# A change to a kernel

A Trainium2 kernel in raw Bass. Each change is traced through the code before it is run; then its result is given, and at the end why.

## The inputs

From the reference program:

~~~python
D_MODEL = 1024
BATCH = 1
SEQ = 1024
DEPTH = 2
DEC_BATCH = 8
DEC_SEQ = 1
PAST_LEN = 1024
PAGE_SIZE = 128
N_A_LAYERS = DEPTH // 2
N_B_LAYERS = DEPTH - N_A_LAYERS
D_RNN = D_MODEL
LRU_HEADS = 8
LRU_BLOCK = D_RNN // LRU_HEADS
LRU_CONV_W = 4
LRU_C = 8.0
N_HEADS = 16
HEAD_DIM = 64
N_KV_HEADS = 4
GROUP = N_HEADS // N_KV_HEADS
Q_WIDTH = N_HEADS * HEAD_DIM
L_CMP = 32
D_CMP = 16
CMP_HIDDEN = 128
L_SEL = 64
TOP_N = 8
WINDOW = 512
Q_BLOCK = 128
ROT_DIM = HEAD_DIM // 4
ROPE_THETA = 500000.0
N_KV_SLOTS = 4
D_FF = 3 * D_MODEL
FFN_CONV_W = 3
N_MOD = 6
EPS = 1e-6
NEG_INF = -1e30
FORCED_SCORE = 1e6
kernel_name = 'hawk_nsa_yoco_decode_step'
~~~

The reference program's inputs, by name, type and shape:

~~~text
x_prompt: float32 [1, 1024, 1024]
x_sample: float32 [8, 1, 1024]
c_prompt: float32 [1, 1024]
c_sample: float32 [8, 1024]
cache_nsa_kv: float32 [80, 128, 4, 4, 64]
page_table: int32 [8, 8]
state_nsa_win: float32 [8, 512, 2, 4, 64]
state_lru_h: float32 [1, 8, 1024]
state_lru_conv: float32 [1, 8, 3, 1024]
state_ffn_conv: float32 [2, 8, 2, 6144]
w_mod: float32 [2, 1024, 6144]
b_mod: float32 [2, 6144]
g_norm: float32 [2, 4, 1024]
w_lru_in: float32 [1, 1024, 2048]
b_lru_in: float32 [1, 2048]
w_lru_conv: float32 [1, 4, 1024]
b_lru_conv: float32 [1, 1024]
w_lru_gate: float32 [1, 2, 8, 128, 128]
b_lru_gate: float32 [1, 2, 1024]
lru_lambda: float32 [1, 1024]
w_lru_out: float32 [1, 1024, 1024]
g_kv: float32 [1024]
w_mod_kv: float32 [1024, 2048]
b_mod_kv: float32 [2048]
w_kv: float32 [1024, 1536]
pe_cmp: float32 [2, 32, 64]
w_cmp1: float32 [2, 2048, 128]
b_cmp1: float32 [2, 128]
w_cmp2: float32 [2, 128, 64]
w_nsa_qg: float32 [1, 1024, 1072]
w_nsa_out: float32 [1, 1024, 1024]
w_ffn_in: float32 [2, 1024, 6144]
w_ffn_conv: float32 [2, 3, 6144]
b_ffn_conv: float32 [2, 6144]
w_ffn_out: float32 [2, 3072, 1024]
~~~

## The kernel

This version passes the check below. Parts that the changes do not touch are left out, as marked.

~~~python
import numpy as np
import concourse.bass as bass
from concourse import mybir
F32 = mybir.dt.float32
F32R = mybir.dt.float32r
I32 = mybir.dt.int32
ALU = mybir.AluOpType
ACT = mybir.ActivationFunctionType
AXX = mybir.AxisListType.X
ds = bass.ds
P = 128
D = 1024
KT = D // P
# ... lines 14 to 16 left out
NCH = 3
CH = TOK // NCH
NC = 1 + NS
# ... lines 20 to 23 left out
PAIRS = 4
CHUNKS = FT // PAIRS
# ... lines 26 to 46 left out
T_LRU, T_LRUO, T_FFN0 = 0, 16, 24
# ... lines 48 to 64 left out
def build(nc, a, o):
# ... lines 66 to 78 left out
    w_raw = [sb(f"w_raw{i}", [P, 1024]) for i in range(2)]
    w_hi = [sb(f"w_hi{i}", [P, 1024], F32R) for i in range(2)]
    w_lo = [sb(f"w_lo{i}", [P, 1024], F32R) for i in range(2)]
# ... lines 82 to 119 left out
    SS = [view("s_hi", 0, [P, KT, TOK], F32R), view("s_lo", 3, [P, KT, TOK], F32R)]
# ... lines 121 to 134 left out
    WX = [(view(f"wx_hi{r}", r, [P, 1024], F32R, 16640), view(f"wx_lo{r}", r, [P, 1024], F32R, 20736)) for r in range(2)]
# ... lines 136 to 138 left out
    L = pack([("lu", [P, TOK + 3], F32), ("uc", [P, TOK], F32), ("hs", [P, TOK], F32), ("tr", [P, TOK], F32),
# ... lines 140 to 144 left out
    K2 = [kvbuf("k2_k", [P, 8, 4, 64], F32, 0), kvbuf("k2_v", [P, 8, 4, 64], F32, 8192)]
# ... lines 146 to 208 left out
    PA = nc.alloc_psum_tensor("PA", [P, NCH, 512], F32).ap()
    PB = nc.alloc_psum_tensor("PB", [P, NCH, 512], F32).ap()
    PC = nc.alloc_psum_tensor("PC", [P, 512], F32).ap()
    PD = nc.alloc_psum_tensor("PD", [P, 512], F32).ap()
    PS = [PA, PB]
    S = {}
    def sem(n):
        if n not in S:
            S[n] = nc.alloc_semaphore(n)
        return S[n]
# ... lines 219 to 228 left out
    def rows_of(pe, landed, bank, cs=csil, tiles=mt, loaded="mt_in"):
        pe.wait_ge(sem(loaded), landed)
        for k in range(KT):
            q = 32 * (k % 4)
            mm = pe.matmul(bank[q:q + 32, 0:2 * P].rearrange("p (e n) -> p e n", n=P), cs[:, NC * k:NC * k + 32],
                           tiles[:, :, k * P:(k + 1) * P], start=(k < 4), stop=(k >= 4), skip_group_check=True)
        mm.then_inc(sem("md_rows"), 1)
    def fold_of(pe, evicted, out, rows=mr, f=fold):
        pe.wait_ge(sem("md_ev"), evicted)
        for e in range(2):
            mm = pe.matmul(out[:, e * NC:(e + 1) * NC], rows[:, e, :], f, start=True, stop=True, skip_group_check=True)
        mm.then_inc(sem("md_fold"), 1)
    def ffn_mod(pe, c, p):
        n = c * PAIRS + (p + 12)
        pe.wait_ge(sem("md_ev"), n)
# ... lines 244 to 246 left out
        if p == 1:
            pe.wait_ge(sem("md_add"), c + 9)
        q = (p - 1) % PAIRS
        fold_of(pe, n, PD[:, 2 * q * NC:2 * (q + 1) * NC])
    def row_out(act, p, bank, rows=mr):
        act.wait_ge(sem("md_rows"), p + 1)
        after(act, sem("md_fold"), p)
        act.activation(rows, bank[:, 0:2 * P].rearrange("p (e n) -> p e n", n=P), ACT.Copy).then_inc(sem("md_ev"), 1)
    def add_bias(dve, d0, n, src, folded):
        t = d0 + FIRST
        dst = modT[:, t:t + n, :] if isinstance(d0, int) else modT[:, ds(t, n), :]
        bias = vec[:, t:t + n] if isinstance(d0, int) else vec[:, ds(t, n)]
        dve.wait_ge(sem("md_fold"), folded)
        dve.tensor_tensor(dst, src.rearrange("p (q c) -> p q c", c=NC), bias.unsqueeze(2).broadcast_to([P, n, NC]),
                          ALU.add).then_inc(sem("md_add"), 1)
# ... lines 262 to 267 left out
    def mod_load(sp, p, tiles=mt):
        after(sp, sem("md_rows"), p)
        t = p * 2 + FIRST
        src = a["mw"][t:t + 2] if isinstance(p, int) else a["mw"][ds(t, 2)]
# ... lines 272 to 278 stand in the diff
        sp.dma_start(mt2[u % 2], a["mw"][t:t + 2].rearrange("t p n -> p t n")).then_inc(sem(f"mt2_in{u % 2}"), 16)
    def v(name, c):
        if isinstance(c, int):
# ... lines 282 to 285 left out
    def flat(ap):
        return ap if ap.ndim == 2 else ap.rearrange({3: "p a b -> p (a b)", 4: "p a b c -> p (a b c)"}[ap.ndim])
    def kslice(ap, k):
# ... lines 289 to 295 stand in the diff
    def square(act, n, k, src):
        if k >= 3:
            act.wait_ge(sem("acc_added"), 7 * (n // 2) + k - 2)
# ... lines 299 to 308 left out
    def stats(pe, n, evicted):
        warm(pe, PC, {1: 12, 3: 26, 5: 12, 7: 16}[n])
# ... lines 311 to 313 left out
        for c in range(KT + 1):
            t = min(c * P, TOK - P)
            mm = pe.matmul(PA[:, 0, c:c + 1], acc[:, t:t + P], ones[:, 0:1], start=True, stop=True, skip_group_check=True)
        mm.then_inc(sem("col_sums"), 1)
        pe.wait_ge(sem("rst_ready"), n // 2 + 1)
        if n < 7:
            after(pe, sem("md_add"), 9 if n == 1 else 0)
            for c in (KT, 0, 1, 2, 3, 4, 5, 6, 7):
                out = PB[:, 2, 0:P] if c == KT else PCD[c // 4][:, c % 4 * P:(c % 4 + 1) * P]
# ... lines 323 to 334 left out
    def ffn_act(act, l):
        E0, D0, t0 = FFN_EV[l], FFN_DONE[l], (T_FFN0, T_FFN1)[l]
        act.wait_ge(sem("x_spill"), (64, 192)[l])
        def pair(c, p, mod):
            n = c * PAIRS + (p + FT * l)
            for b, u in enumerate(("ua", "ub")):
                if p == 0:
                    act.wait_ge(sem("tile_done"), c * 16 + (D0 + b + 1) - 8 * (0 if isinstance(c, int) and c == 0 else 1))
                else:
                    act.wait_ge(sem("tile_done"), c * 16 + (D0 + 2 * p + b + 1))
# ... lines 345 to 347 left out
                act.activation(c3(F[u][:, 2:2 + WIDE]), PS[(D0 + b) % 2][:, :, 0:CW], ACT.Copy).then_inc(sem("ev_act"), 1)
# ... lines 349 to 352 left out
        def first_sums():
            for n in range(KT):
                act.wait_ge(sem("tile_done"), D0 + 10 + n + 1)
                act.activation(c3(O0[:, n, :]), PS[(D0 + n) % 2][:, :, 0:CH], ACT.Copy).then_inc(sem("sum_out"), 1)
# ... lines 357 to 365 left out
    def ffn_dve(dve, l):
# ... lines 367 to 386 left out
        def conv(c, p, n, f):
            for b, (u, z) in enumerate(((F["ua"], F["za"]), (F["ub"], F["zb"]))):
# ... lines 389 to 391 left out
                last = isinstance(c, int) and c == CHUNKS - 1 and p == PAIRS - 1 and b == 1
                if last:
                    dve.wait_ge(sem("tile_done"), c * 16 + (D0 + 2 * p + b + 1))
# ... lines 395 to 398 left out
                    dve.tensor_tensor(u[:, 2 + 2 * CW:2 + TOK], ps[:, 2, 0:TOK - 2 * CW], rms[:, 2 * CW:TOK],
                                      ALU.mult).then_inc(sem("ev_act"), 1)
                    dve.drain()
                else:
                    dve.wait_ge(sem("ev_act"), (c * 8 + (FFN_EV[l] + 2 * p + b + 1)))
# ... lines 404 to 421 left out
        def gated(c, p, n):
# ... lines 423 to 428 left out
            dve.tensor_tensor(G[1][:, p, :], F["g32"], G[0][:, p, :].bitcast(F32), ALU.subtract).then_inc(sem("g_ready"), 1)
        def last_gated(p, n, f):
            dve.wait_ge(sem("gelu_ready"), n + 1)
            for i in range(NCH):
                cs = slice(i * CH, (i + 1) * CH)
# ... lines 434 to 443 left out
                dve.tensor_tensor(G[1][:, p, cs], F["g32"][:, cs], G[0][:, p, cs].bitcast(F32),
                                  ALU.subtract).then_inc(sem("g_third" if i < NCH - 1 else "g_ready"), 1)
        def sums_out(c, first):
            for n in range(KT):
                dve.wait_ge(sem("tile_done"), c * 16 + (D0 + 10 + n + 1 if not (first == "last") else D0 + 8 + n + 1))
# ... lines 449 to 455 left out
        def chunk(c):
            for p in range(PAIRS):
# ... lines 458 to 462 left out
                elif p == 0 and c == 1:
                    dve.wait_ge(sem("tile_done"), D0 + 10 + KT)
# ... lines 465 to 481 left out
    def ffn_pe(pe, tile, norm_tiles, l):
# ... lines 483 to 491 left out
        def up(c, p, w, ws=None):
            for b in range(2):
                pe.wait_ge(sem("w_split"), w + b + 1)
                if p == 1 and not (isinstance(c, int) and c == 0):
                    pe.wait_ge(sem("sum_out"), c * 8 + (V0 + b - 1))
                else:
                    pe.wait_ge(sem("ev_act"), c * 8 + (E0 + 2 * p + b - 1))
                tile(None, ws if ws and b == 0 else (t0 + b) % 2, (D0 + b) % 2, HB, width=CW)
        def down(c, w, last_chunk=False):
            if last_chunk:
                pe.wait_ge(sem("w_split"), w + 1)
                pe.wait_ge(sem("g_ready"), c * PAIRS + (3 + FT * l))
                for b in range(2):
                    pe.wait_ge(sem("ev_act"), c * 8 + (E0 + b + 7))
# ... lines 506 to 509 left out
                for i in range(NCH):
# ... lines 511 to 514 left out
                    for b in range(2):
# ... lines 516 to 518 left out
                        if i == NCH - 1:
                            mm.then_inc(sem("tile_done"), 1)
            else:
                pe.wait_ge(sem("g_ready"), c * PAIRS + (PAIRS + FT * l))
            for d in range(1 if last_chunk else 0, 4):
                pe.wait_ge(sem("w_split"), w + d + 1)
                for b in range(2):
                    if d == 0:
                        pe.wait_ge(sem("ev_act"), c * 8 + (E0 + b + 9))
# ... lines 528 to 567 left out
    def kv_act(act):
# ... lines 569 to 574 left out
        for n in range(12):
# ... lines 576 to 579 left out
            act.wait_ge(sem("tile_done"), KV_DONE + n + 1)
# ... lines 581 to 583 left out
            act.activation(c3(kb[n % 2]), PS[n % 2][:, :, 0:CW], ACT.Copy).then_inc(sem("ev_act"), 1)
# ... lines 585 to 594 left out
    def kv_pe(pe, tile, norm_tiles, first_tiles):
# ... lines 596 to 612 left out
        for n in range(2, 12):
            pe.wait_ge(sem("w_split"), T_KV + n + 1)
            pe.wait_ge(sem("ev_act"), KV_EV + n - 1)
# ... lines 616 to 625 left out
    def kv_dve(dve):
# ... lines 627 to 630 left out
        def scaled(n):
            k = kb[n % 2]
            dve.wait_ge(sem("ev_act"), KV_EV + n + 1)
# ... lines 634 to 638 left out
        def used(n):
# ... lines 640 to 646 left out
            elif n in ROT:
# ... lines 648 to 651 left out
                for c in range(3):
                    u = USE[n] + c
                    dve.wait_ge(sem("aux_done"), u + 1)
                    cs = slice(c * CH, (c + 1) * CH)
                    dve.tensor_tensor(kx[:, cs], PCD[u % 2][:, 0:CH], sinT[:, cs], ALU.mult).then_inc(sem("aux_used"), 1)
# ... lines 657 to 682 left out
        dve.wait_ge(sem("tile_done"), KV_DONE + 12)
# ... lines 684 to 696 left out
    def edge_lo(dve, shift):
        dve.tensor_tensor(HB[1][:, :, NPR:TOK], ts, HB[0][:, :, NPR:TOK].bitcast(F32), ALU.subtract)
        dve.tensor_copy(HB[1][:, :, WIDE - 3:WIDE], mrows(shift)[:, :, 0:3])
        dve.tensor_tensor(HB[1][:, :, TOK:TOK + NC], mrows(shift), HB[0][:, :, TOK:TOK + NC].bitcast(F32),
                          ALU.subtract).then_inc(sem("edge_lo"), 1)
        dve.drain()
    def lo_row(dve, hn, scale, k):
        dve.wait_ge(sem("hi_done"), 8 * hn + k + 1)
        dve.scalar_tensor_tensor(HB[1][:, k, 0:NPR], X[:, k, 0:NPR], mcol(scale, k), HB[0][:, k, 0:NPR].bitcast(F32),
                                 ALU.mult, ALU.subtract).then_inc(sem("h_ready"), 1)
# ... lines 707 to 717 left out
    def q_hi(act, first, last):
        for k in range(first, last):
            if k < KT - 1:
                act.wait_ge(sem("hb_free"), k + 1)
            else:
                act.wait_ge(sem("tile_done"), KV_DONE + 12)
            hi_row(act, 7, k)
    def norm_act(act, n, x_done, scale):
# ... lines 726 to 734 left out
        act.activation(root, PC[:, 0:256], ACT.Sqrt, bias=deps)
        act.activation(rms[:, NPR:TOK], PD[:, 0:NS], ACT.Sqrt, bias=deps).then_inc(sem("sqrt_done"), 1)
        act.wait_ge(sem("rms_spread2"), n // 2)
        act.activation(rms[:, 0:512], PC, ACT.Copy)
        act.activation(rms[:, 512:1024], PD, ACT.Copy).then_inc(sem("rms_out"), 1)
    Q_EV, Q_DONE = 84, 132
    def q_pe(pe, tile):
        for n in range(2, 9):
            pe.wait_ge(sem("w_split"), T_Q + n + 1)
            pe.wait_ge(sem("ev_act"), Q_EV + n - 1)
            tile(None, n % 2, n % 2, HB, width=CW, freed="q_free" if n == 8 else None)
    def gates_pe(pe):
        pe.wait_ge(sem("gate_tanh"), 1)
        for i in range(QT):
            mm = pe.transpose(PC[:, i * 48:(i + 1) * 48], rms[0:48, i * P:(i + 1) * P], ident[0:48, 0:48])
        pe.transpose(PD[0:NS, 0:48], rms[0:48, NPR:TOK], ident[0:48, 0:48]).then_inc(sem("gt_done"), 1)
    def q_rows(n):
        return XQ[:, n * TOK:n * TOK + WIDE] if n < 8 else kx
    def q_act(act):
        act.wait_ge(sem("x_spill"), 128)
        for n in range(9):
            act.wait_ge(sem("tile_done"), Q_DONE + n + 1)
            after(act, sem("q_scaled"), n)
# ... lines 758 to 764 stand in the diff
            q = q_rows(n)
            dve.wait_ge(sem("ev_act"), Q_EV + n + 1)
            dve.tensor_tensor(q[:, 0:TOK], q[:, 0:TOK], rms, ALU.mult)
            dve.drain()
            dve.tensor_scalar(q[:, 0:NPR], q[:, 0:NPR], q[:, TOK:TOK + 1], None, ALU.add)
            dve.tensor_tensor(q[:, NPR:TOK], q[:, NPR:TOK], q[:, TOK + 1:TOK + NC], ALU.add).then_inc(sem("q_scaled"), 1)
        dve.drain()
# ... lines 772 to 778 stand in the diff
        dve.tensor_scalar(gsmp, PD[0:NS, 0:48], 0.5, 0.5, ALU.mult, ALU.add).then_inc(sem("gates_ready"), 1)
        dve.drain()
    def compress_pe(pe, k2, ps):
        for kv in range(2):
            out = ps[kv][:, 0:260].rearrange("p (g c) -> p g c", c=65)
            for m in range(16):
                mm = pe.matmul(out[:, :, 1:65] if m < 8 else out[:, :, 0:64], C["w1k" if kv == 0 else "w1v"][:, m, :],
                               k2(kv, m % 8), start=(m == 0), stop=(m == 15), skip_group_check=True)
        return mm
# ... lines 788 to 793 left out
    def stage_c_pe(pe):
        pe.wait_ge(sem("aux_used"), 24)
        pe.wait_ge(sem("cmp_in"), 16 * 4)
        for kv in range(2):
            for m in range(16):
# ... lines 799 to 812 stand in the diff
        pe.wait_ge(sem("hid_ready"), 1)
        for half in range(2):
            pe.matmul(PA[64 * half:64 * half + 64, 0, 0:126], C["w2"][:, 0, :],
                      C["hid"][:, 0, half:4:2, 0:63], start=True, stop=True)
        for half in range(2):
# ... lines 818 to 824 stand in the diff
            if u >= 2:
                pe.wait_ge(sem("sc_read"), u - 1)
            for r in range(4):
                mm = pe.matmul(blocks(PA[:, u % 2, r * P:(r + 1) * P], i), QR[:, t * 4 + r, i * P:(i + 1) * P],
# ... lines 829 to 833 left out
        for u in range(16):
# ... lines 835 to 840 left out
            for r in range(4):
                mm = pe.transpose(PB[:, u % 2, r * P:(r + 1) * P], pbuf[u % 2][:, 512 + r * P:512 + (r + 1) * P], ident)
            mm.then_inc(sem("ctr_done"), 1)
            pe.wait_ge(sem("md_ev"), 32 + u)
            rows_of(pe, 16 * (u // 2 + 1), PA[:, 2, :], csil2, mt2[u % 2], f"mt2_in{u % 2}")
            if u >= 1:
                if u % 4 == 1:
                    pe.wait_ge(sem("md_add"), 14 + u // 4)
                n = 2 * ((u - 1) % 4) * NC
                fold_of(pe, 32 + u, PB[:, 2, n:n + 2 * NC], mr2, fold2)
            pe.wait_ge(sem("ct_ready"), u + 1)
            if u >= 2:
                pe.wait_ge(sem("oc_done"), u - 1)
# ... lines 854 to 860 stand in the diff
        g.then_inc(sem("hid_ready"), 1)
        def exps(u):
            sc = blocks(pbuf[u % 2][:, 0:512], u % QT)
# ... lines 864 to 866 left out
        for u in range(16):
# ... lines 868 to 872 left out
            act.activation(flat(C["ct"]), PB[:, u % 2, :], ACT.Copy).then_inc(sem("ct_ready"), 1)
            row_out(act, 32 + u, PA[:, 2, :], mr2)
            act.wait_ge(sem("oc_mm"), u + 1)
            act.activation(OC[:, t * 4:t * 4 + 4, i * P:(i + 1) * P], PCD[u % 2].rearrange("p (r n) -> p r n", n=P),
                           ACT.Copy).then_inc(sem("oc_done"), 1)
# ... lines 878 to 891 left out
    def select_four(dve, t, i):
# ... lines 893 to 902 left out
            for n in range(4):
                dve.match_replace(C["im2"][:, h, n, :], C["top"][:, 4 * h + n, :], C["im"][:, h, n, :], TAKEN)
        dve.drain()
# ... lines 906 to 912 stand in the diff
            dve.tensor_copy(C["kc"][hs, :, half, 0:63], PA[hs, 0, 0:126].rearrange("p (t n) -> p t n", n=63))
            cp = dve.tensor_copy(C["vc"][vs, :, 64 * half:64 * half + 64], PA[vs, 1, 0:128].rearrange("p (t n) -> p t n", n=64))
        cp.then_inc(sem("kc_ready"), 1)
# ... lines 916 to 919 left out
        def shifted(u):
            i = u % QT
            ps, s3 = blocks(PA[:, u % 2, :], i), blocks(pbuf[u % 2][:, 0:512], i)
# ... lines 923 to 930 left out
            dve.tensor_tensor(s3, ps, bn(C["cm"], i), ALU.subtract).then_inc(sem("cs_ready"), 1)
# ... lines 932 to 934 left out
        for u in range(16):
# ... lines 936 to 944 left out
            dve.tensor_reduce(C["cs"], s3, AXX, ALU.add)
            dve.drain()
            if i == 0:
                dve.tensor_scalar(C["cs"], C["cs"], 1e-30, None, ALU.max)
# ... lines 949 to 951 left out
            dve.tensor_tensor(s3, s3, bn(C["cs"], i), ALU.mult).then_inc(sem("pc_done"), 1)
# ... lines 953 to 966 left out
            if u >= 4 and u % 4 == 0:
                add_bias(dve, 56 + 2 * u, 8, PB[:, 2, 0:8 * NC], 32 + u)
                if u != 8:
                    prepare(dve, 7 + u // 4)
        add_bias(dve, 88, 8, PB[:, 2, 0:8 * NC], 48)
# ... lines 972 to 988 left out
                to = q_dram[1].rearrange("(n h a d) c -> h a d n c", h=2, a=2, d=8)[h][1 - half]
                sp.dma_start(to, QR[64 * h + 8 * half:64 * h + 8 * half + 8]).then_inc(sem("qpk_out"), 16)
    def pack_in(sp):
# ... lines 992 to 998 stand in the diff
    def turned_out(act):
        act.wait_ge(sem("q_turned"), 1)
        act.dma_start(q_dram[2].rearrange("(t p) c -> p t c", p=P), qpk).then_inc(sem("qpk_turned"), 16)
# ... lines 1002 to 1014 left out
    for _j, (_r, _t, _i) in enumerate(BLOCKS):
        _tiles = []
        for _b in range(2):
# ... lines 1018 to 1021 left out
            _tiles += [(_b, _k, _pos + _n) for _n, _k in enumerate(_kt)]
# ... lines 1023 to 1045 left out
    def att_pe(pe):
# ... lines 1047 to 1049 left out
        pe.wait_ge(sem("md_add"), 18)
        pe.wait_ge(sem("q_back"), 16 * 4)
        def scores(g):
            r, t, i = BLOCKS[GROUPS[g][0]]
            after(pe, sem("max_done"), 2 * (g - 1))
            for b, k, x, n, w in runs(g, False):
                for half in range(2):
                    hs = slice(64 * half, 64 * half + 64)
# ... lines 1058 to 1097 left out
        to = pt[g % 2][:, :, 0:n * P].rearrange("p h (n q) -> p h n q", q=P)[:, :, :, 64 * e:64 * e + 64]
        return to, PCD[e].rearrange("p (h n q) -> p h n q", h=2, q=64)[:, :, 0:n, :]
    def att_act(act):
        def copy_out(g):
# ... lines 1102 to 1104 left out
            act.activation(to, of, ACT.Copy).then_inc(sem("pt0_ready"), 1)
            if g % 2:
                act.wait_ge(sem("t1_done"), g + 1)
                to, of = half_rows(g, 1)
                act.activation(to, of, ACT.Copy).then_inc(sem("pt_odd_ready"), 1)
# ... lines 1110 to 1123 left out
    def att_dve(dve):
# ... lines 1125 to 1151 left out
        def add(j):
# ... lines 1153 to 1155 left out
            dve.tensor_tensor(dst, dst, PS[j % 2][:, 2, 0:P], ALU.add).then_inc(sem("oc_added"), 1)
# ... lines 1157 to 1202 left out
    def smp_pe(pe):
# ... lines 1204 to 1214 left out
        for s in range(NS + 1):
# ... lines 1216 to 1241 left out
            if s < NS:
                for c in range(2):
                    new_rows(pe, s, 1, rows(PA[:, c, :], 0, 512, s), lambda t: big[:, 4 * c:4 * c + 4, 512 + t * P:512 + (t + 1) * P])
                new_rows(pe, s, 1, rows(PB[:, 0, :], 0, 512, s), lambda t: skw[s % 2][:, t, :]).then_inc(sem("page_used"), 1)
# ... lines 1246 to 1249 left out
        pe.matmul(PD[:, 256:304], sE, gsmp, start=True, stop=True, skip_group_check=True).then_inc(sem("sgate_mm"), 1)
        pe.wait_ge(sem("pc_ready"), 1)
        pe.matmul(PC[:, 0:64], perm, s_c, start=True, stop=True).then_inc(sem("simp_mm"), 1)
        pe.wait_ge(sem("sp_ready"), 1)
        pe.transpose(PD[0:64, 0:P], s_c, ident).then_inc(sem("sT_done"), 1)
# ... lines 1255 to 1257 left out
        pe.transpose(PB[0:NS, 1, P:2 * P], pnew[:, 1, :], ident).then_inc(sem("sT_done"), 1)
# ... lines 1259 to 1274 left out
        pe.transpose(PB[0:NS, 1, 0:P], pnew[:, 0, :], ident).then_inc(sem("sT_done"), 1)
# ... lines 1276 to 1280 left out
        value_rows(0, lambda cs: pnT[:, 0, cs], lambda s: v_new[0:NS, 0, :], False, True).then_inc(sem("so_mm"), 1)
# ... lines 1282 to 1286 left out
    def smp_act(act):
# ... lines 1288 to 1295 left out
        for n, (buf, w) in enumerate(((s_c, 63), (s_w, 513), (s_s, 1025))):
            if n == 2:
# ... lines 1298 to 1300 left out
                act.activation(pnT[:, 1, :], PB[0:NS, 1, P:2 * P], ACT.Copy).then_inc(sem("pT_early"), 1)
# ... lines 1302 to 1305 left out
        act.activation(pT[:, 0:4, :].rearrange("p k n -> p (k n)"), PA[:, 0, :], ACT.Copy).then_inc(sem("pT_half"), 1)
        for k in range(KT):
            if k == 0:
                act.wait_ge(sem("so_copied"), 1)
            act.activation(OS[1][:, k, :], OC[:, k, :], ACT.Copy).then_inc(sem("o_hi"), 1)
    def smp_dve(dve):
# ... lines 1312 to 1314 left out
        for b, src in enumerate((ts, QR[:, :, NPR:TOK])):
            for par in range(2):
                for t in range(2):
                    for half in range(2):
                        hs = slice(64 * half, 64 * half + 64)
# ... lines 1320 to 1323 left out
        for s in range(NS):
            dve.wait_ge(sem("skc_done"), s + 1)
            dve.tensor_copy(kcs, PC[:, 0:126].rearrange("p (t n) -> p t n", n=63))
            dve.tensor_copy(vcs[0:63, s, :], PD[0:63, 0:256]).then_inc(sem("skc_ready"), 1)
# ... lines 1328 to 1380 left out
        dve.tensor_copy(s_w[:, 0:512].rearrange("p (a n) -> p a n", n=256), PB[:, 0:3:2, 0:256]).then_inc(sem("so_rows"), 1)
        dve.wait_ge(sem("so_done"), 1)
        rows4 = PC.rearrange("p (a t s x) -> p a t s x", a=2, t=2, s=2)
        for t in range(2):
            for half in range(2):
                hs = slice(64 * half, 64 * half + 64)
# ... lines 1387 to 1392 left out
        for k in range(KT):
            dve.wait_ge(sem("o_hi"), k + 1)
            dve.tensor_tensor(OS[0][:, k, :], OC[:, k, :], OS[1][:, k, :].bitcast(F32), ALU.subtract).then_inc(sem("o_ready"), 1)
# ... lines 1396 to 1423 left out
    def _(sp):
# ... lines 1425 to 1431 left out
        def tile_load(t, b):
            after(sp, sem("w_split"), t - 1)
            src = a["w"][t] if isinstance(t, int) else a["w"][ds(t, 1)].rearrange("o p n -> (o p) n")
            sp.dma_start(w_raw[b], src).then_inc(sem(f"w_in{b}"), 16)
# ... lines 1436 to 1455 left out
        with sp.Fori(1, KT) as j:
# ... lines 1457 to 1460 left out
        mod_load(sp, 8)
        for n in range(KT):
            if n + 2 < KT:
# ... lines 1464 to 1471 stand in the diff
                sp.dma_start(X.rearrange("p k t -> p (k t)"), a["xT"]).then_inc(sem("x_back"), 16)
        def spill(x_done):
            for k in range(0, KT, 2):
# ... lines 1475 to 1511 left out
        sp.wait_ge(sem("tile_done"), 124)
# ... lines 1513 to 1518 left out
        sp.wait_ge(sem("tile_done"), 141)
# ... lines 1520 to 1536 left out
        sp.wait_ge(sem("tile_done"), 142)
# ... lines 1538 to 1550 left out
    def _(pool):
        def split(t, b, landed, done, into=None, raw=None):
            hi, lo = into or (w_hi[b], w_lo[b])
            raw = w_raw[b] if raw is None else raw
            pool.wait_ge(sem(f"w_in{b}"), landed)
            after(pool, sem("tile_done"), done)
            pool.tensor_tensor(hi, raw, zero.broadcast_to([P, 1024]), ALU.add)
            pool.drain()
            pool.tensor_tensor(lo, raw, hi.bitcast(F32), ALU.subtract).then_inc(sem("w_split"), 1)
        def first_splits(t0, n, d0, r):
            for i in range(n):
                done = d0 + (-1, 0, 0, 2, 1)[i] if i < 5 else d0 + i - 1
                split(None, (t0 + i) % 2, 16 * ((t0 + i) // 2 + 1), done, WX[r] if i == 2 else None)
        def splits(t0, n, d0):
            rolled(pool, 0, n // 2, lambda i: [split(None, (t0 + c) % 2, i * 16 + 16 * ((t0 + c) // 2 + 1),
                                                     i * 2 + (d0 + c - 1)) for c in range(2)])
            if n % 2:
                split(None, (t0 + n - 1) % 2, 16 * ((t0 + n - 1) // 2 + 1), d0 + n - 2)
        def ffn_splits(t0, d0):
            first_splits(t0, 8, d0, 0)
            done = [-1, 0, 1, 2, 4, 6, 8, 10, 11, 12, 13, 14]
            rolled(pool, 1, CHUNKS, lambda c: [split(None, (t0 + i) % 2, c * 96 + 16 * ((t0 + 8 - 12 + i) // 2 + 1),
                                                     c * 16 + (d0 - 8 + done[i])) for i in range(12)])
            for i, d in enumerate((-1, 0, 2, 4)):
# ... lines 1575 to 1581 stand in the diff
        stage_c_pool(pool)
        att_pool(pool)
        split(None, T_O % 2, 16 * (T_O // 2 + 1), 140, WO, wo_raw)
        for i in range(1, 8):
            split(None, (T_O + i) % 2, 16 * ((T_O + i) // 2 + 1), 140 + i, None)
        ffn_splits(T_FFN1, 149)
    @block.scalar
    def _(act):
# ... lines 1590 to 1593 left out
        def squares(n, src, ready):
# ... lines 1595 to 1602 left out
            act.activation(c3(rms), PA[:, :, 0:CH], ACT.Sqrt, bias=deps).then_inc(sem("sqrt_done"), 1)
        def root(n):
            act.wait_ge(sem("col_sums"), n // 2 + 1)
            act.activation(rst, PA[:, 0, 0:KT + 1], ACT.Sqrt, bias=deps).then_inc(sem("sqrt_done"), 1)
            if n < 7:
                for half in range(2):
                    act.wait_ge(sem("rms_spread"), n + half)
                    act.activation(rms[:, half * 512:half * 512 + 512], PCD[half], ACT.Copy).then_inc(sem("row_out"), 1)
# ... lines 1611 to 1621 left out
        for b in range(4):
            act.wait_ge(sem("mod_mm"), b + 1)
            act.activation(mrow[:, b, :], PB[:, b, :] if b < 3 else PC, ACT.Copy).then_inc(sem("mod_row"), 1)
        act.wait_ge(sem("prep_done"), 1)
        modulate(0, HA, 1, 0)
        def lru_gates(j):
            row_out(act, j, PD)
            for c in range(NCH):
# ... lines 1630 to 1633 left out
                cs = slice(c * CH, (c + 1) * CH)
                act.activation(L["tr"][:, cs], PC[:, 0:CH], ACT.Tanh, bias=v("b_lru_gate", j), scale=0.5)
                act.activation(L["ti"][:, cs], PD[:, 0:CH], ACT.Tanh, bias=v("b_lru_gate", j + 8),
                               scale=0.5).then_inc(sem("gate_ev"), 1)
# ... lines 1638 to 1648 left out
        def lru_tail():
            j = KT - 1
            row_out(act, j, PD)
            for c in range(NCH):
# ... lines 1653 to 1655 left out
                cs = slice(c * CH, (c + 1) * CH)
                act.activation(L["tr"][:, cs], GB[c][0], ACT.Tanh, bias=v("b_lru_gate", j), scale=0.5)
                act.activation(L["ti"][:, cs], GB[c][1], ACT.Tanh, bias=v("b_lru_gate", j + 8),
                               scale=0.5).then_inc(sem("gate_ev"), 1)
# ... lines 1660 to 1665 left out
                act.activation(L["lq"][:, cs], L["lq"][:, cs], ACT.Identity, bias=lhalf, scale=0.5).then_inc(sem("t3_ready"), 1)
            act.wait_ge(sem("root_used"), j)
            for c in range(NCH):
                cs = slice(c * CH, (c + 1) * CH)
                act.activation(rms[:, cs], L["tr"][:, cs], ACT.Sqrt).then_inc(sem("root_ready"), 1)
        def lru_y(j):
            act.drain()
            act.wait_ge(sem("tile_done"), j * 2 + 1)
            act.activation(mark, deps[0:1, :], ACT.Copy)
            act.activation(c3(kslice(Y, j)), PA[:, :, 0:CH], ACT.Gelu_apprx_tanh, bias=v("b_lru_in", j)).then_inc(sem("ev_act"), 1)
        def lru_u(j):
            act.drain()
            act.wait_ge(sem("tile_done"), j * 2 + 2)
            act.activation(mark, deps[0:1, :], ACT.Copy)
            act.activation(c3(L["lu"][:, 3:3 + TOK]), PB[:, :, 0:CH], ACT.Identity,
                           bias=v("b_lru_in", j + 8)).then_inc(sem("ev_act"), 1)
# ... lines 1682 to 1691 left out
        lru_u(1)
        with act.Fori(2, KT) as j:
            lru_gates(j - 1)
            lru_y(j)
# ... lines 1696 to 1707 stand in the diff
        for k in range(KT):
            act.wait_ge(sem("sum_out"), CHUNKS * 8 - 8 + k + 1)
            square(act, 3, k, O0[:, k, :])
        root(3)
# ... lines 1712 to 1719 left out
        for n in range(KT):
            act.wait_ge(sem("tile_done"), 141 + n + 1)
            square(act, 5, n, PS[(141 + n) % 2][:, :, 0:CH])
            act.activation(c3(O1[:, n, :]), PS[(141 + n) % 2][:, :, 0:CH], ACT.Copy).then_inc(sem("ev_act"), 1)
# ... lines 1724 to 1731 left out
    def _(pe):
# ... lines 1733 to 1739 left out
        def tile(t, ws, ps, acts, K=KT, kw=P, off=0, h0=None, between=None, hs="h_ready", width=CH, freed=None):
            whi, wlo = (w_hi[ws], w_lo[ws]) if isinstance(ws, int) else ws
            for k in range(K):
                if h0 is not None:
                    pe.wait_ge(sem(hs), h0 + k + 1)
                w0 = k * kw + off
                for n, (w, x) in enumerate(((whi, acts[0]), (whi, acts[1]), (wlo, acts[0]))):
                    for c in range(NCH):
                        mm = pe.matmul(PS[ps][:, c, 0:width], w[:, w0:w0 + P], x[:, k, c * width:(c + 1) * width],
                                       start=(k == 0 and n == 0), stop=(k == K - 1 and n == 2))
                if freed and k < K - 1:
                    mm.then_inc(sem(freed), 1)
                if between and k >= KT - NCH:
                    between(k - (KT - NCH))
            mm.then_inc(sem("tile_done"), 1)
# ... lines 1755 to 1771 left out
        def norm_tiles(t, p0, hn, evicted, n):
            r = NREG[n]
            root = NB[r][f"t0_{r}"]
            for b in range(2):
                pe.wait_ge(sem("w_split"), t + b + 1)
                after(pe, sem("ev_act"), evicted + b)
# ... lines 1778 to 1800 left out
            pe.matmul(PD[:, 0:NS], ones, rms[:, NPR:TOK], start=True, stop=True).then_inc(sem("part_sums"), 1)
# ... lines 1802 to 1807 left out
            for k, b in [(k, b) for k in range(KT - 2) for b in range(2)] + [(6, 0), (7, 0), (6, 1), (7, 1)]:
                pe.wait_ge(sem("h_ready"), 8 * hn + k + 1)
                mm = terms(b, k, ((w_hi, HB[1]),), False, k == KT - 1)
                if k == KT - 1:
                    mm.then_inc(sem("tile_done"), 1)
                if (k, b) == (3, 1):
                    spread()
        def first_tiles(t, p0, hn, evicted):
            pe.wait_ge(sem("edge_hi"), hn)
            for part in range(2):
                if part:
                    pe.wait_ge(sem("edge_lo"), hn)
                for b in range(2):
                    if part == 0:
                        pe.wait_ge(sem("w_split"), t + b + 1)
                        after(pe, sem("ev_act"), evicted + b)
# ... lines 1824 to 1832 left out
                    if part == 1:
                        mm.then_inc(sem("tile_done"), 1)
        def lru_mod(j):
            after(pe, sem("gate_ev"), j * 3)
            rows_of(pe, j * 16 + 16, PD)
            if not isinstance(j, int) or j > 0:
                pe.wait_ge(sem("ev_act"), j * 2 + 2)
                fold_of(pe, j, PB[:, 2, CH:CH + 2 * NC])
        def gate_chunk(j, c):
            if c == 0:
                lru_mod(j)
            pe.wait_ge(sem("uc_ready"), j + 1)
            pe.wait_ge(sem("gw_in"), (j + 1) * 16)
            after(pe, sem("gate_ev"), j * 3 + c)
            x = L["uc"][:, c * CH:(c + 1) * CH]
            pe.matmul(PC[:, 0:CH], L["gw"][:, 0:P], x, start=True, stop=True)
            if c == 0:
                pe.wait_ge(sem("md_ev"), j + 1)
            pe.matmul(PD[:, 0:CH], L["gw"][:, P:2 * P], x, start=True, stop=True).then_inc(sem("gate_mm"), 1)
        def lru_pair(j):
            for b in range(2):
                pe.wait_ge(sem("w_split"), j * 2 + b + 1)
                after(pe, sem("ev_act"), j * 2 + b - 1)
                if b and (not isinstance(j, int) or j > 1):
                    pe.wait_ge(sem("md_add"), j - 1)
                first = isinstance(j, int) and j == 0
                tile(None, b, b, HA, h0=0 if first and b == 0 else None,
                     between=None if first or b else lambda c: gate_chunk(j - 1, c))
        lru_pair(0)
        lru_pair(1)
# ... lines 1863 to 1881 stand in the diff
                    pe.wait_ge(sem("w_split"), i * 2 + t0 + b + 1)
                    after(pe, sem("ev_act"), i * 2 + ev0 + b - 1)
# ... lines 1884 to 1900 stand in the diff
        kv_pe(pe, tile, norm_tiles, first_tiles)
        q_pe(pe, tile)
        stage_c_pe(pe)
# ... lines 1904 to 1906 left out
        stats(pe, 5, (sem("ev_act"), 101))
# ... lines 1908 to 1910 left out
    def _(dve):
# ... lines 1912 to 1953 left out
        def modulate(n, src, dst, scale, shift):
# ... lines 1955 to 1969 left out
            for k in range(KT + 1):
# ... lines 1971 to 1975 left out
                if k >= 1:
                    dve.wait_ge(sem("hi_done"), k)
                    dve.tensor_tensor(dst[1][:, k - 1, 0:NPR], b[f"h{(k - 1) % 2}_{NREG[n]}"][:, 0:NPR],
                                      dst[0][:, k - 1, 0:NPR].bitcast(F32), ALU.subtract).then_inc(sem("h_ready"), 1)
            dve.drain()
        def residual(r, n, src, gate, scale=None, shift=None):
# ... lines 1982 to 1994 left out
            if n < 7:
                dve.wait_ge(sem("row_out"), n + 1)
# ... lines 1997 to 2036 left out
        def lru_conv(j):
            lu, uc = L["lu"], L["uc"]
            dve.wait_ge(sem("z_ready"), j + 1)
            dve.scalar_tensor_tensor(uc[:, 0:NPR], lu[:, 2:2 + NPR], v("w_lru_conv", j + 16), uc[:, 0:NPR], ALU.mult, ALU.add)
            dve.scalar_tensor_tensor(uc[:, NPR:TOK], lu[:, 3 + NPR:3 + TOK], v("w_lru_conv", j + 24),
                                     kslice(L["lsc"], j), ALU.mult, ALU.add)
            dve.tensor_copy(kslice(L["ltail"], j), lu[:, NPR:TOK + 3])
            dve.drain()
            dve.scalar_tensor_tensor(uc[:, 0:NPR], lu[:, 1:1 + NPR], v("w_lru_conv", j + 8), uc[:, 0:NPR], ALU.mult, ALU.add)
            dve.drain()
            dve.scalar_tensor_tensor(uc[:, 0:NPR], lu[:, 0:NPR], v("w_lru_conv", j), uc[:, 0:NPR], ALU.mult,
                                     ALU.add).then_inc(sem("uc_ready"), 1)
        def lru_decay(j):
            tr, ti, q, am, uc = (L[n] for n in ("tr", "ti", "lq", "am", "uc"))
            dve.wait_ge(sem("gate_ev"), j * 3 + 3)
            dve.scalar_tensor_tensor(ti, ti, 1.0, uc, ALU.add, ALU.mult).then_inc(sem("u_used"), 1)
            dve.wait_ge(sem("t3_ready"), j + 1)
            dve.scalar_tensor_tensor(am, tr, 1.0, q, ALU.add, ALU.mult)
            dve.drain()
            dve.scalar_tensor_tensor(q, am, 2.0, q, ALU.subtract, ALU.mult)
            dve.drain()
            dve.scalar_tensor_tensor(am, tr, 1.0, q, ALU.subtract, ALU.mult)
            dve.scalar_tensor_tensor(q, ti, -1.0, q, ALU.mult, ALU.mult).then_inc(sem("ti_used"), 1)
            dve.drain()
        def lru_state(j):
            q, am, hs = L["lq"], L["am"], L["hs"]
            dve.wait_ge(sem("root_ready"), j + 1)
            dve.tensor_tensor(q, q, rms, ALU.mult).then_inc(sem("root_used"), 1)
            dve.tensor_tensor(ts[:, 0, :], am[:, NPR:TOK], kslice(L["lh0"], j), ALU.mult)
            dve.drain()
            dve.tensor_tensor_scan(hs[:, 0:NPR], am[:, 0:NPR], q[:, 0:NPR], 0.0, ALU.mult, ALU.add)
            dve.tensor_tensor(hs[:, NPR:TOK], q[:, NPR:TOK], ts[:, 0, :], ALU.add).then_inc(sem("lq_used"), 1)
            dve.drain()
            dve.tensor_copy(kslice(L["hlast"], j), hs[:, NPR - 1:TOK])
            dve.drain()
            dve.tensor_tensor(hs, hs, kslice(Y, j), ALU.mult)
            dve.drain()
            dve.tensor_copy(kslice(SS[0], j), hs)
            dve.drain()
            dve.tensor_tensor(kslice(SS[1], j), hs, kslice(SS[0], j).bitcast(F32), ALU.subtract).then_inc(sem("s_ready"), 1)
            dve.drain()
        def lru_tail():
            j = KT - 1
            tr, ti, q, am, uc, hs = (L[n] for n in ("tr", "ti", "lq", "am", "uc", "hs"))
            for c in range(NCH):
                cs = slice(c * CH, (c + 1) * CH)
                dve.wait_ge(sem("gate_ev"), j * 3 + c + 1)
                dve.scalar_tensor_tensor(ti[:, cs], ti[:, cs], 1.0, uc[:, cs], ALU.add, ALU.mult)
                dve.wait_ge(sem("t3_ready"), j + c + 1)
                dve.scalar_tensor_tensor(am[:, cs], tr[:, cs], 1.0, q[:, cs], ALU.add, ALU.mult)
                dve.drain()
                dve.scalar_tensor_tensor(q[:, cs], am[:, cs], 2.0, q[:, cs], ALU.subtract, ALU.mult)
                dve.drain()
                dve.scalar_tensor_tensor(am[:, cs], tr[:, cs], 1.0, q[:, cs], ALU.subtract, ALU.mult)
                dve.scalar_tensor_tensor(q[:, cs], ti[:, cs], -1.0, q[:, cs], ALU.mult, ALU.mult)
                dve.drain()
            for c in range(NCH):
                cs = slice(c * CH, (c + 1) * CH)
                ps = slice(c * CH, min((c + 1) * CH, NPR))
                dve.wait_ge(sem("root_ready"), j + c + 1)
                dve.tensor_tensor(q[:, cs], q[:, cs], rms[:, cs], ALU.mult)
                if c == NCH - 1:
                    dve.tensor_tensor(ts[:, 0, :], am[:, NPR:TOK], kslice(L["lh0"], j), ALU.mult)
                dve.drain()
                dve.tensor_tensor_scan(hs[:, ps], am[:, ps], q[:, ps], hs[:, c * CH - 1:c * CH] if c else 0.0, ALU.mult, ALU.add)
                if c == NCH - 1:
                    dve.tensor_tensor(hs[:, NPR:TOK], q[:, NPR:TOK], ts[:, 0, :], ALU.add)
                    dve.drain()
                    dve.tensor_copy(kslice(L["hlast"], j), hs[:, NPR - 1:TOK])
                dve.drain()
                y = kslice(Y, j)
                dve.tensor_tensor(y[:, cs], hs[:, cs], y[:, cs], ALU.mult)
# ... lines 2109 to 2136 stand in the diff
        ffn_dve(dve, 0)
        residual(1, 3, O0, 5, 13, 12)
        lo_rows(dve, 2, 4, 13)
        kv_dve(dve)
# ... lines 2141 to 2243 left out
    for kv, n in ((0, "w1k"), (1, "w1v")):
# ... lines 2245 to 2259 left out
def _arrange(g):
    y = g["y"].reshape(P, KT, TOK).transpose(2, 1, 0).reshape(TOK, D)
    kv = g["kvT"].reshape(6, 256, TOK).transpose(2, 0, 1).reshape(TOK, 6, 4, 64)
# ... lines 2263 to 2292 left out
~~~

## The check

Each version is built for the chip and then run in the instruction-level simulator with its race detector on. The run must end, and the outputs must be finite and agree with the reference within bounds. A version can fail by a data race, a semaphore race, a deadlock, NaN or inf, wrong values, a read of memory that it has not written, or a refusal by the build. The simulator fills memory that was never written with NaN and refuses most reads of bytes that still belong to an earlier tile. The race detector takes semaphore waits and drains, with what follows from them, as order. Queue order serves between TensorE's matmuls and transposes, except in the row-tile case below; on another engine it does not order a compute instruction's write after an earlier compute instruction's read, whatever the distance. It also counts as data races, when nothing orders them, two engines on one PSUM bank and 32-partition quadrant, reads included; two matmuls from different row tiles of one tiling mode into one bank and quadrant; and two Pool instructions in which different Q7 cores both read or both write the same 16 partitions, the cores being counted from each operand's start partition. A wait on an engine's compute instruction covers its earlier compute instructions. Most reads of SBUF or PSUM bytes last written under another tensor's name are refused, padding included.

## Change 1, to the kernel above

~~~diff
--- before.py
+++ after.py
@@ -272,7 +272,7 @@
         sp.dma_start(tiles, src.rearrange("t p n -> p t n")).then_inc(sem("mt_in"), 16)
     def mod_load_c(sp, u):
         if u == 1:
-            sp.wait_ge(sem("hid_done"), 1)
+            sp.wait_ge(sem("cmp_mm"), 2)
         if u >= 2:
             sp.wait_ge(sem("md_rows"), 32 + u - 1)
         t = (32 + u) * 2 + FIRST
@@ -289,7 +289,7 @@
         return ap[:, k, :] if isinstance(k, int) else ap[:, ds(k, 1), :].rearrange("p o n -> p (o n)")
     NREG = {0: 0, 1: 0, 2: 0, 3: 1, 4: 1, 5: 0, 6: 0, 7: 2}
     ACC = {1: 2, 3: 2, 5: 0, 7: 2}
-    GB = [(PC[:, 0:CH], PD[:, 0:CH]), (PA[:, 0, 0:CH], PA[:, 1, 0:CH]), (PA[:, 2, 0:CH], PB[:, 0, 0:CH])]
+    GB = [(PC[:, 0:CH], PD[:, 0:CH]), (PB[:, 0, 0:CH], PB[:, 1, 0:CH]), (PB[:, 2, 0:CH], PC[:, 0:CH])]
     def sq_of(n, k):
         r = ACC[n]
         return NB[r][f"sq{k % 2}_{r}"] if k else NB[r][f"t0_{r}"]
@@ -758,7 +758,7 @@
             act.activation(c3(q_rows(n)), PS[n % 2][:, :, 0:CW], ACT.Copy).then_inc(sem("ev_act"), 1)
         act.wait_ge(sem("q_scaled"), 9)
         act.activation(rms, kx[:, 0:TOK], ACT.Tanh, scale=0.5).then_inc(sem("gate_tanh"), 1)
-        act.wait_ge(sem("pe_rows"), 1)
+        act.wait_ge(sem("cmp_mm"), 1)
         act.activation(flat(C["ct"])[:, 0:2 * P], PC[:, 0:2 * P], ACT.Copy).then_inc(sem("b1_rows"), 1)
     def q_dve(dve):
         for n in range(9):
@@ -772,7 +772,7 @@
         dve.tensor_copy(ts, QR[:, :, NPR:TOK]).then_inc(sem("ts_kept"), 1)
         dve.memset(flat(C["kc"]), 0.0)
         dve.memset(flat(C["vc"]), 0.0)
-        dve.wait_ge(sem("pe_done"), 1)
+        dve.wait_ge(sem("cmp_mm"), 3)
         dve.tensor_tensor(C["b1c"], PD[:, 64:66], vec[:, VC["b_cmp1"]:VC["b_cmp1"] + 2], ALU.add).then_inc(sem("b1_ready"), 1)
         dve.wait_ge(sem("gt_done"), 1)
         dve.tensor_scalar(flat(gtok), PC[:, 0:QT * 48], 0.5, 0.5, ALU.mult, ALU.add)
@@ -799,14 +799,14 @@
                 q = 32 * (m % 4)
                 mm = pe.matmul(PC[q:q + 32, kv * P:(kv + 1) * P], C["pe"][:, 16 * kv + m:16 * kv + m + 32],
                                C["w1k" if kv == 0 else "w1v"][:, m, :], start=(m < 4), stop=(m >= 12), skip_group_check=True)
-        mm.then_inc(sem("pe_rows"), 1)
+        mm.then_inc(sem("cmp_mm"), 1)
         pe.wait_ge(sem("ev_act"), Q_EV + 8)
-        compress_pe(pe, lambda kv, m: K2[kv][:, m, :, :], [PB[:, 0, :], PB[:, 1, :]]).then_inc(sem("hid_done"), 1)
+        compress_pe(pe, lambda kv, m: K2[kv][:, m, :, :], [PB[:, 0, :], PB[:, 1, :]]).then_inc(sem("cmp_mm"), 1)
         pe.wait_ge(sem("b1_rows"), 1)
         for kv in range(2):
             mm = pe.matmul(PD[:, 64 + kv:65 + kv], flat(C["ct"])[:, kv * P:(kv + 1) * P], fold2[:, 0:1], start=True, stop=True,
                            skip_group_check=True)
-        mm.then_inc(sem("pe_done"), 1)
+        mm.then_inc(sem("cmp_mm"), 1)
         pe.wait_ge(sem("b1_ready"), 1)
         gates_pe(pe)
         pe.wait_ge(sem("ev_act"), Q_EV + 9)
@@ -818,7 +818,7 @@
             for t in range(2):
                 mm = pe.matmul(PA[64 * half:64 * half + 63, 1, t * 64:(t + 1) * 64], C["hid"][:, 1, 2 * t + half, 0:63],
                                C["w2"][:, 1, :], start=True, stop=True, skip_group_check=True)
-        mm.then_inc(sem("kc_done"), 1)
+        mm.then_inc(sem("cmp_mm"), 1)
         pe.wait_ge(sem("kc_ready"), 1)
         def scores(u):
             t, i = u // QT, u % QT
@@ -854,7 +854,7 @@
             pe.matmul(PCD[u % 2], C["vc"][:, t, :], flat(C["ct"]), start=True, stop=True).then_inc(sem("oc_mm"), 1)
         fold_of(pe, 48, PB[:, 2, 6 * NC:8 * NC], mr2, fold2)
     def stage_c_act(act):
-        act.wait_ge(sem("hid_done"), 1)
+        act.wait_ge(sem("cmp_mm"), 2)
         act.wait_ge(sem("b1_ready"), 1)
         for kv in range(2):
             g = act.activation(C["hid"][:, kv, :, 0:63], hidden(PB[:, kv, :]), ACT.Gelu_apprx_tanh, bias=C["b1c"][:, kv:kv + 1])
@@ -906,7 +906,7 @@
         dve.tensor_scalar(selm[:, 2 * t:2 * t + 2, i:i + 4, :], C["im2"], TAKEN, NEG, ALU.not_equal,
                           ALU.mult).then_inc(sem("sel_ready"), 1)
     def stage_c_dve(dve):
-        dve.wait_ge(sem("kc_done"), 1)
+        dve.wait_ge(sem("cmp_mm"), 4)
         for half in range(2):
             hs = slice(64 * half, 64 * half + 64)
             vs = slice(64 * half, 64 * half + 63)
@@ -992,7 +992,7 @@
         sp.wait_ge(sem("kb_rotated"), 4)
         for dst, src in ((cosT, a["cos_packed"]), (sinT, a["sin_packed"])):
             sp.dma_start(dst, src).then_inc(sem("qpk_in"), 16)
-        sp.wait_ge(sem("kc_done"), 1)
+        sp.wait_ge(sem("cmp_mm"), 4)
         sp.wait_ge(sem("qpk_out"), 16 * 6)
         for i, dst in enumerate((qpk, qsw)):
             sp.dma_start(dst, q_dram[i].rearrange("(t p) c -> p t c", p=P)).then_inc(sem("qpk_in"), 16)
@@ -1464,8 +1464,8 @@
                 tile_load(T_LRUO + n + 2, n % 2)
             if 1 <= n <= 4:
                 mod_load(sp, 8 + n)
-            if n == 0:
-                sp.wait_ge(sem("s_ready"), KT)
+            if n == 1:
+                sp.wait_ge(sem("s_ready"), KT + 2)
                 sp.dma_start(o["lru_tail"], L["ltail"].rearrange("p a b -> p (a b)")).then_inc(sem("out_lru"), 16)
                 sp.dma_start(o["lru_h"], L["hlast"].rearrange("p a b -> p (a b)")).then_inc(sem("out_lru"), 16)
                 sp.wait_ge(sem("out_lru"), 32)
@@ -1575,7 +1575,13 @@
                 split(None, (t0 + i) % 2, 16 * ((t0 + 68 + i) // 2 + 1), d0 + 88 + d)
         pool.memset(zero, 0.0)
         pool.drain()
-        splits(T_LRU, 24, 0)
+        splits(T_LRU, 16, 0)
+        split(None, 0, 16 * (T_LRUO // 2 + 1), 15)
+        pool.wait_ge(sem("uc_ready"), KT)
+        split(None, 1, 16 * (T_LRUO // 2 + 1), 16)
+        pool.wait_ge(sem("w_split"), T_LRUO + 3)
+        for n, done in ((3, 18), (4, 17), (5, 20), (6, 21), (7, 22)):
+            split(None, n % 2, 16 * ((T_LRUO + n) // 2 + 1), done)
         ffn_splits(T_FFN0, 24)
         first_splits(T_KV, 12, 120, 1)
         splits(T_Q, 9, 132)
@@ -1696,12 +1702,15 @@
             lru_root(j - 1)
             lru_u(j)
         lru_tail()
+        act.wait_ge(sem("w_in0"), 16 * ((T_LRUO + 2) // 2 + 1))
+        act.activation(WX[1][0], w_raw[0], ACT.Copy).then_inc(sem("wx_hi"), 1)
+        row_out(act, 8, PC)
         for n in range(KT):
             act.wait_ge(sem("tile_done"), 16 + n + 1)
             square(act, 1, n, PS[n % 2][:, :, 0:CH])
             act.activation(c3(O1[:, n, :]), PS[n % 2][:, :, 0:CH], ACT.Copy).then_inc(sem("ev_act"), 1)
-            if n < 4:
-                row_out(act, 8 + n, PC)
+            if 2 <= n < 5:
+                row_out(act, 8 + n - 1, PC)
         root(1)
         norm_act(act, 2, 0, 4)
         ffn_act(act, 0)
@@ -1863,19 +1872,43 @@
         with pe.Fori(2, KT) as j:
             lru_pair(j)
         lru_mod(KT - 1)
+        def out_terms(n, k, thirds=range(NCH)):
+            for i, (w, x) in enumerate(((w_hi[n], SS[0]), (w_hi[n], SS[1]), (w_lo[n], SS[0]))):
+                for c in thirds:
+                    mm = pe.matmul(PS[n][:, c, 0:CH], w[:, k * P:(k + 1) * P], x[:, k, c * CH:(c + 1) * CH],
+                                   start=(k == 0 and i == 0), stop=(k == KT - 1 and i == 2))
+            return mm
+        pe.wait_ge(sem("w_split"), T_LRUO + 1)
+        pe.wait_ge(sem("ev_act"), 2 * KT)
+        for k in range(6):
+            pe.wait_ge(sem("s_ready"), k + 1)
+            out_terms(0, k)
         pe.wait_ge(sem("uc_ready"), KT)
         pe.wait_ge(sem("gw_in"), KT * 16)
         pe.wait_ge(sem("gate_ev"), 3 * (KT - 1))
-        pe.wait_ge(sem("ev_act"), 2 * KT)
+        pe.wait_ge(sem("md_add"), 7)
         for c in range(NCH):
             x = L["uc"][:, c * CH:(c + 1) * CH]
             pe.matmul(GB[c][0], L["gw"][:, 0:P], x, start=True, stop=True)
             if c == 0:
                 pe.wait_ge(sem("md_ev"), KT)
+            if c == 2:
+                pe.wait_ge(sem("gate_ev"), 3 * KT - 2)
             pe.matmul(GB[c][1], L["gw"][:, P:2 * P], x, start=True, stop=True).then_inc(sem("gate_mm"), 1)
+        pe.wait_ge(sem("s_ready"), 7)
+        out_terms(0, 6)
         pe.wait_ge(sem("gate_ev"), 3 * KT)
-        pe.wait_ge(sem("md_add"), 7)
-        fold_of(pe, 8, PB[:, 2, CH:CH + 2 * NC])
+        fold_of(pe, 8, PD[:, P:P + 2 * NC])
+        pe.wait_ge(sem("w_split"), T_LRUO + 2)
+        for k in range(7):
+            out_terms(1, k)
+        rows_of(pe, 16 * 9, PC)
+        for c in range(NCH):
+            pe.wait_ge(sem("s_ready"), KT + c)
+            for n in range(2):
+                mm = out_terms(n, KT - 1, [c])
+                if c == NCH - 1:
+                    mm.then_inc(sem("tile_done"), 1)
         def project(t0, p0, ev0, acts, n, ready):
             def pair(i):
                 for b in range(2):
@@ -1884,17 +1917,17 @@
                     first = isinstance(i, int) and b == 0
                     tile(None, WO if first else (t0 + b) % 2, (p0 + b) % 2, acts, h0=0 if first else None, hs=ready)
             rolled(pe, 0, n // 2, pair)
-        for n in range(KT):
+        for n in range(2, KT):
             pe.wait_ge(sem("w_split"), T_LRUO + n + 1)
             pe.wait_ge(sem("ev_act"), 16 + n - 1)
-            if n == 1:
+            tile(None, WX[1] if n == 2 else n % 2, n % 2, SS)
+            if n == 2:
                 pe.wait_ge(sem("md_add"), 8)
-            tile(None, n % 2, n % 2, SS, h0=0 if n == 0 else None, hs="s_ready")
-            if n < 4:
-                pe.wait_ge(sem("md_ev"), 8 + n)
-                rows_of(pe, 16 * (9 + n), PC)
-            if 1 <= n <= 4:
-                fold_of(pe, 8 + n, PD[:, 2 * (n - 1) * NC:2 * n * NC])
+            if n < 5:
+                pe.wait_ge(sem("md_ev"), 8 + n - 1)
+                rows_of(pe, 16 * (9 + n - 1), PC)
+            if n < 6:
+                fold_of(pe, 8 + n - 1, PD[:, 2 * (n - 2) * NC:2 * (n - 1) * NC])
         stats(pe, 1, (sem("ev_act"), 24))
         ffn_pe(pe, tile, norm_tiles, 0)
         stats(pe, 3, (sem("sum_out"), CHUNKS * 8))
@@ -2109,28 +2142,34 @@
                 dve.drain()
                 dve.tensor_copy(SS[0][:, j, cs], y[:, cs])
                 dve.drain()
-                last = dve.tensor_tensor(SS[1][:, j, cs], y[:, cs], SS[0][:, j, cs].bitcast(F32), ALU.subtract)
-            last.then_inc(sem("s_ready"), 1)
+                dve.tensor_tensor(SS[1][:, j, cs], y[:, cs], SS[0][:, j, cs].bitcast(F32),
+                                  ALU.subtract).then_inc(sem("s_ready"), 1)
+            dve.wait_ge(sem("wx_hi"), 1)
+            dve.tensor_tensor(WX[1][1], w_raw[0], WX[1][0].bitcast(F32), ALU.subtract).then_inc(sem("w_split"), 1)
             dve.drain()
         pair = PB[:, 2, CH:CH + 2 * NC]
         lru_conv(0)
         lru_decay(0)
         lru_conv(1)
         lru_state(0)
-        with dve.Fori(2, KT) as j:
+        with dve.Fori(2, KT - 1) as j:
             add_bias(dve, j * 2 - 4, 2, pair, j - 1)
             lru_decay(j - 1)
             lru_conv(j)
             lru_state(j - 1)
+        add_bias(dve, 10, 2, pair, 6)
+        lru_decay(KT - 2)
+        lru_state(KT - 2)
         add_bias(dve, 12, 2, pair, 7)
+        lru_conv(KT - 1)
         lru_tail()
-        add_bias(dve, 14, 2, pair, 8)
+        add_bias(dve, 14, 2, PD[:, P:P + 2 * NC], 8)
         prepare(dve, 2)
-        for k in range(1, 5):
+        for k in range(1, 6):
             acc_add(dve, 1, k)
         add_bias(dve, 16, 8, PD[:, 0:8 * NC], 12)
         prepare(dve, 4)
-        for k in range(5, KT):
+        for k in range(6, KT):
             acc_add(dve, 1, k)
         residual(0, 1, O1, 2, 4, 3)
         lo_rows(dve, 1, 2, 4)
~~~

### Trace

**Step 1. The hunks in order.**
- `mod_load_c`: `hid_done` 1 becomes `cmp_mm` 2.
- `GB`: chunk 1 moves to PB banks 0 and 1; chunk 2 to PB bank 2 and PC.
- `q_act`, `q_dve`, stage C on PE, ACT, DVE, SP: `pe_rows`, `hid_done`, `pe_done`, `kc_done` become `cmp_mm` 1, 2, 3, 4.
- SP: the LRU state stores move to n == 1 and wait `s_ready` KT+2.
- Pool: 16 rolled splits, then tiles 16 and 17, a wait on `w_split` 19, then tiles 19 to 23. Tile 18 leaves Pool.
- ACT: writes `WX[1][0]` from `w_raw[0]`, increments `wx_hi`; the row copies shift.
- PE: `out_terms` computes tiles 16 and 17 piecewise into PA and PB; the gates are interleaved; tile 18 uses `WX[1]`; folds shift.
- DVE tail: `s_ready` per third; it writes `WX[1][1]` and increments `w_split`; loop j is shortened, conv 7 follows state 6; `acc_add` split moves.

**Step 2. `cmp_mm`.** All four increments are on PE matmuls, in the order rows, compress, fold, values. The Trainium skill (TensorE: Matmul & The Clock Gate) says matmuls complete in program order, so values 1 to 4 name one event each. The old waits map one to one. No other engine increments it.

**Step 3. GB banks.** Do the gates overwrite live PSUM? PA now holds tile 16, started by `out_terms(0, k)`, so chunk 1 goes to PB. PB held tile 15; `ev_act` 2*KT = 16 covers its copy. PB bank 2 also held `pair`; `md_add` 7 covers it: five adds for j = 2..6, then `add_bias(dve, 10,...)` is six and `add_bias(dve, 12,...)` seven. The second PC use waits `gate_ev` 3*KT-2 = 22, the end of chunk 0's two Tanh reads. Chunk 0's PD write follows `md_ev` 8. These closures hold.

**Step 4. The loop restructuring.** Can it deadlock? PE's k = 0..5 need `s_ready` 6, given by `lru_state(5)` at j = 6. DVE then waits fold 6, from `lru_mod(6)` inside `lru_pair(7)`, and fold 7, from `lru_mod(KT-1)`, both earlier on PE than `out_terms`. Conv 7 then yields `uc_ready` 8 and PE's gates follow. `s_ready` 7 comes from `lru_state(6)`, before conv 7. No cycle appears in the printed lines.

**Step 5. Tile 16/17 sums.** `fold_of(pe, 8, PD[:, P:...])` follows `gate_ev` 24, so PD's chunk 0 has been read. `out_terms(1,k)` overwrites PB after the same wait. `rows_of(pe, 144, PC)` is after it as well. `s_ready` reaches 7 + 3 = 10; PE waits 8, 9, 10 per third, SP waits 10. Starts occur only at k = 0, once per bank, with no other `start` into PA or PB between. `tile_done` becomes 17 then 18.

**Step 6. Later rows.** At n = 2 PE waits `md_ev` 9, does `rows_of` 160, fold 9; ACT's `row_out` p = 9 waits `md_rows` 10 and `md_fold` 9. At n = 5 only the fold for 12 runs, needing `md_ev` 12 from ACT at n = 4. DVE's `acc_add` to 5 needs square 5 after tile 5, which precedes fold 12 without needing it. Order is consistent. PD is rewritten after `md_add` 8.

**Step 7. `w_split` has two producers.** Previously Pool alone counted, so value t+1 meant tile t was split. Now Pool gives counts 17 (tile 16) and 18 (tile 17), and DVE gives `dve.tensor_tensor(WX[1][1], ...).then_inc(sem("w_split"), 1)`, meant as 19. Is DVE's increment ordered after Pool's eighteenth?

DVE waits `wx_hi` 1. ACT gives it after `w_in0` 160, ten loads, the tenth being tile 18. SP issues that in `tile_load(18, 0)` after `w_split` t - 1 = 17. So only Pool's seventeenth is behind the chain (`after`'s body is not printed; its uses read as a wait for that count).

**Step 8. Other chains to Pool's eighteenth.** Pool's tile 17 waits `uc_ready` KT, `w_in1` 144 and `tile_done` 16. `uc_ready` orders Pool after DVE's conv 7, the wrong direction. DVE's tail needs `gate_ev` 22..24, `t3_ready` and `root_ready` from ACT. These rest on PE's gate matmuls, which precede `pe.wait_ge(sem("w_split"), T_LRUO + 2)`. DVE's `s_ready` 10 needs no PE work past that wait; its next PE-dependent wait, fold 8, comes after the increment and is itself earlier on PE. Pool's own wait `w_split` 19 follows its eighteenth, so it orders only tiles 19 onward. Some ACT tail lines are left out, but ACT has no printed reason to wait on the split.

**Step 9. What the waits then mean.** With Pool at 17, DVE's increment can raise the value to 18. Two waits accept that: PE's `w_split` 18 before `out_terms(1, k)`, and SP's `tile_load(19, 1)`. PE could then read an unfinished `w_hi[1]`/`w_lo[1]`, and SP could overwrite `w_raw[1]` while Pool reads it. Pool probably finishes much sooner by time, because it starts at conv 7 while DVE runs the whole tail; yet time is not an order. The Trainium skill (Trainium Architecture — The Big Picture) says engines synchronise only through semaphores. Both waits at 18 can be met by different increments.

**Step 10. Remaining split counts.** Value 19 needs all three increments, since Pool stops there, so PE's n = 2 and the load of tile 20 are sound. Tile 19's split waits `tile_done` 18; tile 20's wait of 17 is enough for slot 0; 21, 22, 23 wait 20, 21, 22, matching slot reuse. ACT's read of `w_raw[0]` precedes DVE through `wx_hi`.

**Step 11. `WX[1]` bytes.** It lies in region 1 at 16640 to 24832. What else lives there during the LRU tail is set in lines left out, so it cannot be decided here.

**Step 12. Weighing.** The PSUM moves, counts and progress close. The unordered DVE and Pool increments of `w_split` stand on every schedule as a missing order, even though simulated timing likely gives right values. The forecast is a report of a semaphore race on `w_split` at 18; the region 1 overlay is the lesser, undecided risk.

Verdict before the run: it fails with a semaphore race (chance of passing: 21 in 100).

### Result

The version failed with a semaphore race.

~~~text
SemaphoreRace: DVE (I-27417) increments semaphore 109:w_split from 18 to 19 and is not ordered after SP (I-298)'s wait for it >= 18, which can be met by Pool (I-2699) (incremented it to 18) and also by this update: on hardware the wait may pass after either.
~~~

## Trying a fix

Steps 7 to 9 found this: DVE's `w_split` update to 19 is unordered after Pool's update to 18, so SP's wait for 18, and PE's too, can count either. DVE must itself wait for `T_LRUO + 2` before incrementing; this keeps the new split.

~~~diff
--- before.py
+++ after.py
@@ -2146,4 +2146,5 @@
                                   ALU.subtract).then_inc(sem("s_ready"), 1)
             dve.wait_ge(sem("wx_hi"), 1)
+            dve.wait_ge(sem("w_split"), T_LRUO + 2)
             dve.tensor_tensor(WX[1][1], w_raw[0], WX[1][0].bitcast(F32), ALU.subtract).then_inc(sem("w_split"), 1)
             dve.drain()
~~~

Only Pool can bring the count to 18 before DVE's update, so that update now follows every increment counted by the waits of SP and PE. Pool's eighteenth needs `uc_ready` 8, `w_in1` 144 and `tile_done` 16, all available without the DVE tail's end, so no cycle is added. The undecided risk is the hidden overlay of `WX[1]`, or another fault behind this one. Chance of passing: 82 in 100.

The patched version passed the check.

The run confirms that the added wait closes the reported race and builds no deadlock; the patched version was not run on a chip. The patch cures the fault, because only Pool can now bring `w_split` to 18. It gives up one freedom: DVE's write of `WX[1][1]` can no longer run ahead of Pool's split of tile 17. Tile 18 still leaves Pool as intended. That no cycle is added rested partly on left-out lines of SP, which issues the loads; the run bears it out.

## Why change 1 failed

A wait for a count is safe from an uncounted increment that could meet it in a counted one's place only where that increment is ordered after the wait or after the increments that the wait counted; the message applies this rule. Before the change, in the printed lines, Pool alone raised `w_split`, so its program order gave each count one source.

A chip could be harmed (not run): the Trainium skill has the engines synchronise only through semaphores, so the overwrite and the early read of step 9 were open.

The trace in hindsight. Steps 7 to 9 decided the case and hold: the two producers, the missing chain from Pool's eighteenth increment, and SP's load of tile 19 as an exposed wait. The recount agrees: ten loads on slot 0 give 160, tile 17's load gives 144, `s_ready` ends at 10, and `md_add` 7 is five loop adds plus two.

Step 7 rested partly on the unprinted body of `after`, and step 8 on left-out ACT lines; the message agrees with both. Step 11 left the region 1 overlay open. The patched version keeps that overlay and passes, so the check finds no fault in it. The message names only SP; PE's equal exposure at 18 follows from the printed wait `T_LRUO + 2`, but no run reported it.

To carry over. When an engine joins another as a producer on a counting semaphore, check, for each wait that should not count its increment, that the increment is ordered after that wait or after the increments that the wait counted; otherwise the newcomer may meet the wait in their place.
